# A change to a kernel

A Trainium2 kernel in Tile. Each change is traced through the code before it is run; then its result is given, and at the end why.

## The inputs

From the reference program:

~~~python
D_MODEL = 1024
BATCH = 1
SEQ = 2048
DEPTH = 1
CTX_LEN = 256
GRID_W = 64
W_CONV = D_MODEL
W_LRU = D_MODEL
LRU_BLOCKS = 8
LRU_BW = W_LRU // LRU_BLOCKS
CONV_A_WIDTH = 3
CONV_B_WIDTH = 4
LRU_C = 8.0
RMS_EPS = 1e-6
PROJ_WIDTHS = (W_CONV, W_CONV, W_CONV, W_CONV, W_LRU, W_LRU, D_MODEL, D_MODEL)
SPLIT_POINTS = tuple(int(v) for v in np.cumsum(PROJ_WIDTHS)[:-1])
D_IN = int(sum(PROJ_WIDTHS))
kernel_name = "hybrid_shortconv_rglru_dit_block"
_drawn_inputs = setup_inputs
def setup_inputs(seed: int = 0) -> dict:
    key = jax.random.key(seed)
    ks = jax.random.split(key, 20)
    f32 = jnp.float32
    nrm = lambda k, shape, s: jax.random.normal(k, shape, f32) * s
    x = nrm(ks[0], (BATCH, SEQ, D_MODEL), 1.0)
    c = nrm(ks[1], (BATCH, D_MODEL), 1.0)
    ctx = nrm(ks[2], (BATCH, CTX_LEN, D_MODEL), 1.0)
    c_ctx = nrm(ks[3], (D_MODEL,), 1.0)
    w_ada = nrm(ks[4], (DEPTH, D_MODEL, 3 * D_MODEL), D_MODEL ** -0.5)
    b_ada = nrm(ks[5], (DEPTH, 3 * D_MODEL), 0.02)
    norm_g = 1.0 + nrm(ks[6], (DEPTH, D_MODEL), 0.05)
    w_in = nrm(ks[7], (DEPTH, D_MODEL, D_IN), D_MODEL ** -0.5)
    conv3_w = nrm(ks[8], (DEPTH, CONV_A_WIDTH, W_CONV), CONV_A_WIDTH ** -0.5)
    conv4_w = nrm(ks[9], (DEPTH, CONV_B_WIDTH, W_LRU), CONV_B_WIDTH ** -0.5)
    conv4_b = nrm(ks[10], (DEPTH, W_LRU), 0.02)
    lru_wr = nrm(ks[11], (DEPTH, 2, LRU_BLOCKS, LRU_BW, LRU_BW), LRU_BW ** -0.5)
    lru_br = nrm(ks[12], (DEPTH, 2, W_LRU), 0.02)
    lru_wi = nrm(ks[13], (DEPTH, 2, LRU_BLOCKS, LRU_BW, LRU_BW), LRU_BW ** -0.5)
    lru_bi = nrm(ks[14], (DEPTH, 2, W_LRU), 0.02)
    a_pow = jax.random.uniform(ks[15], (DEPTH, 2, W_LRU), f32, 0.9, 0.999)
    base = a_pow ** (1.0 / LRU_C)
    lru_lambda = jnp.log(base) - jnp.log1p(-base)
    w_out_a = nrm(ks[16], (DEPTH, W_CONV, D_MODEL), W_CONV ** -0.5)
    w_out_b = nrm(ks[17], (DEPTH, W_LRU, D_MODEL), W_LRU ** -0.5)
    w_o = nrm(ks[18], (DEPTH, D_MODEL, D_MODEL), D_MODEL ** -0.5)
    final_g = 1.0 + nrm(ks[19], (D_MODEL,), 0.05)
    return {"x": x, "c": c, "ctx": ctx, "c_ctx": c_ctx, "w_ada": w_ada, "b_ada": b_ada,
            "norm_g": norm_g, "w_in": w_in, "conv3_w": conv3_w, "conv4_w": conv4_w,
            "conv4_b": conv4_b, "lru_wr": lru_wr, "lru_br": lru_br, "lru_wi": lru_wi,
            "lru_bi": lru_bi, "lru_lambda": lru_lambda, "w_out_a": w_out_a,
            "w_out_b": w_out_b, "w_o": w_o, "final_g": final_g}
def setup_inputs(seed=0):
    import zlib
    import numpy as np
    out = dict(_drawn_inputs(seed))
    spreads = {}
    factors = {'ctx': 10.762, 'lru_br': 26.868, 'lru_bi': 8.0}
    for name, (base, spread) in spreads.items():
        noise = np.random.default_rng([zlib.crc32(name.encode()), seed]).standard_normal(out[name].shape)
        drawn = base * np.exp(spread * noise) if base else spread * noise
        out[name] = __import__('jax').numpy.asarray(drawn.astype(out[name].dtype))
    for name, factor in factors.items():
        out[name] = (out[name] * factor).astype(out[name].dtype)
    return out
~~~

## The kernel

This version passes the check below.

~~~python
from contextlib import ExitStack
import concourse.bass as bass
import concourse.tile as tile
from concourse import mybir
from concourse._compat import with_exitstack
F32 = mybir.dt.float32
F32R = mybir.dt.float32r
AF = mybir.ActivationFunctionType
ALU = mybir.AluOpType
PSUM = bass.MemoryType.PSUM
P = 128
D = 1024
K = D // P
SEQ = 2048
CTX = 256
T = 512
NT = SEQ // T
ROW = 64
EPS = 1e-6
PARAMS = (("g", K), ("bada", 3 * K), ("w3", 3 * K), ("w4", 4 * K), ("b4", K), ("br", 2 * K),
          ("bi", 2 * K), ("lam", 2 * K), ("fg", K), ("c", K), ("cc", K))
NPAR = sum(n for _, n in PARAMS)
@with_exitstack
def trunk(ctx: ExitStack, tc: tile.TileContext, par, eye2, xT, ctxT, wada, wgate, crow, win, woa, wob, wo, lru, out):
    nc = tc.nc
    act, dve, pe = nc.scalar, nc.vector, nc.tensor
    A = act.activation
    def load(dst, src):
        nc.sync.dma_start(out=dst, in_=src)
    def stt(o, a, s, b, op0, op1, **kw):
        dve.scalar_tensor_tensor(o, a, s, b, op0=op0, op1=op1, **kw)
    M, AD, SU = ALU.mult, ALU.add, ALU.subtract
    ps = ctx.enter_context(tc.tile_pool(name="ps", bufs=6, space=PSUM))
    bd = ctx.enter_context(tc.tile_pool(name="bd", bufs=2, space=PSUM))
    cst = ctx.enter_context(tc.tile_pool(name="cst", bufs=1))
    big = ctx.enter_context(tc.tile_pool(name="big", bufs=4))
    wp = ctx.enter_context(tc.tile_pool(name="wp", bufs=2))
    def acc(name):
        return ps.tile([P, T], F32, tag="acc", name=name)
    h_dram = tc.dram_tile([2, P, K, T], F32, name="h_dram")
    pk_dram = tc.dram_tile([K, 2, P, 3, T], F32, name="pk_dram")
    yl_dram = tc.dram_tile([K, NT, P, T], F32, name="yl_dram")
    pa_dram = tc.dram_tile([K, NT, P, T], F32, name="pa_dram")
    ctx.enter_context(tc.manual_schedule())
    pr = cst.tile([P, NPAR], F32, name="pr")
    load(pr, par)
    eye = cst.tile([2, 2], F32, name="eye")
    load(eye, eye2)
    pv, o = {}, 0
    for nme, n in PARAMS:
        pv[nme] = pr[:, o:o + n]
        o += n
    def col(nme, j):
        return pv[nme][:, j:j + 1]
    ones = cst.tile([P, P], F32, name="ones")
    dve.memset(ones, 1.0)
    epsd = cst.tile([P, 1], F32, name="epsd")
    dve.memset(epsd, EPS)
    sc = cst.tile([P, K, 2], F32, name="sc")
    A(sc[:, :, 0], pv["c"], AF.Sigmoid)
    A(sc[:, :, 1], pv["cc"], AF.Sigmoid)
    dve.tensor_mul(sc[:, :, 0], sc[:, :, 0], pv["c"])
    dve.tensor_mul(sc[:, :, 1], sc[:, :, 1], pv["cc"])
    ns = cst.tile([P, 2 * K], F32, name="ns")
    hs = cst.tile([P, 2 * K], F32, name="hs")
    st = cst.tile([P, K, 2], F32, name="st")
    ab = cst.tile([P, 2, 2, K], F32, name="ab")
    gate = cst.tile([P, K], F32, name="gate")
    order = []
    for hf in range(2):
        for c in range(K):
            order += [win[4 * K + c], win[2 * K + c], win[c], win[K + c], win[3 * K + c]]
        order += [win[6 * K + d] for d in range(K)]
        order += [woa[d] for d in range(K)]
    for hf in range(2):
        order += [win[5 * K + c] for c in range(K)]
        order += [win[7 * K + d] for d in range(K)]
        order += [wob[d] for d in range(K)]
        order += [wo[d] for d in range(K)]
    raws, parts, special = {}, {}, {}
    def fetch(i):
        if i < len(order) and i not in raws:
            raws[i] = wp.tile([P, K, P], F32, tag="wr", name=f"wr{i}")
            load(raws[i], order[i])
    def split(i):
        if i >= len(order):
            return
        fetch(i)
        if i in special:
            hi, lo = special[i]()
        else:
            hi = wp.tile([P, K, P], F32R, tag="wh", name=f"wh{i}")
            lo = wp.tile([P, K, P], F32R, tag="wl", name=f"wl{i}")
        A(hi, raws[i], AF.Copy)
        dve.tensor_sub(lo, raws[i], hi)
        parts[i] = (hi, lo)
        fetch(i + 1)
    def gemm(dst, w, x, passes=(0, 1, 2), ks=range(K)):
        (wh, wl), (xh, xl) = w, x
        for j in passes:
            a, b = ((wh, xh), (wl, xh), (wh, xl))[j]
            for k in ks:
                pe.matmul(dst, a[:, k, :], b[:, k, :], start=j == 0 and k == 0, stop=j == 2 and k == K - 1)
    def unit(i, t, x, mid=None):
        a = acc(f"a{i}_{t}")
        if mid:
            gemm(a, parts[i], x[t], (0,))
            mid()
            gemm(a, parts[i], x[t], (1, 2))
        else:
            gemm(a, parts[i], x[t])
        return a
    def rsq(dst, ss, tmp):
        A(dst, ss, AF.Ln, bias=epsd, scale=1.0 / D)
        A(dst, dst, AF.Exp, scale=-0.5)
        stt(tmp, dst, -0.5 / D, dst, M, M)
        stt(tmp, ss, D * EPS, tmp, AD, M)
        stt(dst, tmp, 1.5, dst, AD, M)
    def bcast_sum(src):
        a = acc("ss")
        n = src.shape[-1]
        pe.matmul(a[:, :n], ones, src, start=True, stop=True)
        return a[:, :n]
    def pq(tag, name, dt=F32R):
        return big.tile([P, K, T], dt, tag=tag, name=name)
    def pair(tag, name):
        return [(pq(tag, f"{name}{t}h"), pq(tag, f"{name}{t}l")) for t in range(2)]
    lag = []
    def flush():
        while lag:
            lag.pop(0)()
    def put(dst, k, x):
        hi, lo = dst[0][:, k, :], dst[1][:, k, :]
        A(hi, x, AF.Copy)
        lag.append(lambda: dve.tensor_sub(lo, x, hi))
    def put_h(dst, k, x):
        hi, lo = dst[0][:, k, :], dst[1][:, k, :]
        b = ab[:, 0, 1, k:k + 1]
        A(hi, x, AF.Identity, bias=b)
        lag.append(lambda: stt(lo, x, b, hi, AD, SU))
    def mod(x, rs, k, v=0):
        stt(x, x, ab[:, v, 0, k:k + 1], rs, M, M)
    hT = pair("P", "hA")
    cxs = ExitStack()
    cx = cxs.enter_context(tc.tile_pool(name="cx", bufs=1))
    hc = cx.tile([P, K, CTX], F32, name="hc")
    xs = [pq("Q", f"xs{t}", F32) for t in range(2)]
    qt = pq("Q", "qt", F32)
    rss = [qt[:, 0, :], qt[:, 1, :], qt[:, 2, :CTX]]
    w23 = []
    def square(x, n, key, j):
        sq = qt[:, key:K:K - 1 - key, :n] if j == 0 else qt[:, 3 + 2 * (j % 2):5 + 2 * (j % 2), :n]
        A(sq, x[:, 2 * j:2 * j + 2, :], AF.Square)
        return sq
    def sums(x, n, key):
        s2 = square(x, n, key, 0)
        for j in range(1, K // 2):
            dve.tensor_add(s2, s2, square(x, n, key, j))
        dve.tensor_add(rss[key], rss[key], qt[:, K - 1, :n])
    def newton(key, n, b):
        tmp_, r = qt[:, K - 1, :n], rss[key]
        stt(tmp_, r, -0.5 / D, r, M, M)
        stt(tmp_, b, D * EPS, tmp_, AD, M)
        stt(r, tmp_, 1.5, r, AD, M)
    def hmod(t, *ks):
        for k in ks:
            mod(xs[t][:, k, :], rss[t], k)
    def hput(t, *ks):
        for k in ks:
            put_h(hT[t], k, xs[t][:, k, :])
    def los(n):
        for _ in range(n):
            lag.pop(0)()
    def rln(key, b):
        A(rss[key], b, AF.Ln, bias=epsd, scale=1.0 / D)
        A(rss[key], rss[key], AF.Exp, scale=-0.5)
    def hcmod(k):
        mod(hc[:, k, :], rss[2], k, 1)
        A(hc[:, k, :], hc[:, k, :], AF.Identity, bias=ab[:, 1, 1, k:k + 1])
    def wdest(j):
        def f():
            if not w23:
                w23.append(pq("Q", "w23"))
            return [w23[0][:, :, (2 * j + h) * P:(2 * j + h + 1) * P] for h in range(2)]
        return f
    def wdest4():
        w = pq("Q", "w4x")
        return w[:, :, 0:P], w[:, :, P:2 * P]
    special[2], special[3], special[4] = wdest(0), wdest(1), wdest4
    with tc.tile_pool(name="s0", bufs=1) as s0:
        wcs = {}
        def xload(t):
            for j in range(2):
                k = slice(j * K // 2, (j + 1) * K // 2)
                load(xs[t][:, k, :], xT[t, :, k, :])
        def wload(m, mid=None):
            wcs[m] = s0.tile([P, K, 4 * P], F32, tag="wc", name=f"wc{m}", bufs=2)
            for j in range(2):
                k = slice(j * K // 2, (j + 1) * K // 2)
                load(wcs[m][:, k, :], wada[m, :, k, :])
                if mid and j == 0:
                    xload(0)
        wload(0)
        wload(1, "x0")
        lam = pv["lam"]
        t0 = s0.tile([P, 2 * K], F32, name="t0")
        t1 = s0.tile([P, 2 * K], F32, name="t1")
        q = s0.tile([P, 2 * K], F32, name="q")
        stt(t0, lam, -1.0, lam, M, ALU.max)
        A(t0, t0, AF.Exp, scale=-1.0)
        dve.tensor_scalar(q, t0, 2.0, None, op0=AD)
        dve.reciprocal(q, q)
        dve.tensor_mul(q, q, t0)
        dve.tensor_mul(t0, q, q)
        dve.memset(t1, 1.0 / 19)
        for j in range(17, 0, -2):
            dve.tensor_mul(t1, t1, t0)
            dve.tensor_scalar(t1, t1, 1.0 / j, None, op0=AD)
        dve.tensor_mul(t1, t1, q)
        dve.tensor_scalar(q, lam, -1.0, 0.0, op0=M, op1=ALU.max)
        stt(t1, t1, 2.0, q, M, AD)
        dve.tensor_scalar(ns, t1, -8.0, None, op0=M)
        dve.tensor_scalar(hs, t1, 4.0, None, op0=M)
        rows = {}
        def matvec(m, ks=range(K)):
            if 0 in ks:
                rows[m] = acc(f"row{m}")[:2, :]
            for k in ks:
                pe.matmul(rows[m], sc[:, k, :], wcs[m][:, k, :], start=k == 0, stop=k == K - 1)
        def evac(m):
            r = rows[m]
            rows[m] = s0.tile([2, 4 * P], F32, tag="rows", name=f"rows{m}", bufs=2)
            A(rows[m], r, AF.Copy)
        def turn(m):
            mv = bd.tile([P, T], F32, tag="bd", name="mods")[:, :8].rearrange("p (a j v) -> p a j v", a=2, j=2)
            for a in range(2):
                for j in range(2):
                    q_ = (2 * a + j) * P
                    pe.matmul(mv[:, a, j, :], rows[m][:, q_:q_ + P], eye, start=True, stop=True)
            k = 2 * m
            for v in range(2):
                s_, b_ = ab[:, v, 0, k:k + 2], ab[:, v, 1, k:k + 2]
                dve.tensor_add(s_, mv[:, 0, :, v], pv["bada"][:, K + k:K + k + 2])
                dve.tensor_add(b_, mv[:, 1, :, v], pv["bada"][:, k:k + 2])
                stt(s_, s_, 1.0, pv["g"][:, k:k + 2], AD, M)
        matvec(0)
        wload(2)
        evac(0)
        sums(xs[0], T, 0)
        matvec(1, range(4))
        turn(0)
        matvec(1, range(4, 6))
        b0 = bcast_sum(rss[0])
        rln(0, b0)
        matvec(1, range(6, K))
        wload(3)
        fetch(0)
        fetch(1)
        load(hc, ctxT)
        xload(1)
        evac(1)
        newton(0, T, b0)
        matvec(2, range(5))
        turn(1)
        matvec(2, range(5, K))
        hmod(0, 0, 1)
        hput(0, 0, 1)
        hmod(0, 2, 3)
        evac(2)
        hput(0, 2, 3)
        los(4)
        matvec(3, range(4))
        turn(2)
        matvec(3, range(4, K))
        hmod(0, 4, 5)
        split(0)
        hput(0, 4, 5)
        los(2)
        split(1)
        evac(3)
        sums(hc, CTX, 2)
        aL, aG = acc("aL"), acc("aG")
        k6, k8 = range(6), range(6, K)
        def lg(p_, ks):
            for i, a in enumerate((aL, aG)):
                gemm(a, parts[i], hT[0], (p_,), ks)
        lg(0, k6)
        turn(3)
        hmod(0, 6, 7)
        hput(0, 6, 7)
        los(2)
    lg(1, k6)
    b2 = bcast_sum(rss[2])
    lg(0, k8)
    lg(1, k8)
    lg(2, range(K))
    for half in range(2):
        base = half * 7 * K
        ya = []
        with tc.tile_pool(name=f"lp{half}", bufs=1) as lp:
            def lt(tag, bufs=1, shape=(P, T), dt=F32):
                return lp.tile(list(shape), dt, tag=tag, name=tag, bufs=bufs)
            def scan(o, a, u, init):
                dve.tensor_tensor_scan(o, a, u, init, op0=M, op1=AD)
            wrs = {}
            def bd_fetch(c):
                if c < K:
                    wrs[c] = lt("br", 1, (P, 4, P))
                    load(wrs[c], lru[c])
            bd_fetch(0)
            def step(c):
                S = {}
                i0 = base + 5 * c
                def bd_split():
                    S["bw"] = lt("bh", 1, (P, 4, P), F32R), lt("bl", 1, (P, 4, P), F32R)
                    A(S["bw"][0], wrs[c], AF.Copy)
                    dve.tensor_sub(S["bw"][1], wrs[c], S["bw"][0])
                    bd_fetch(c + 1)
                def conv4(a, xc, r):
                    A(xc, a, AF.Identity, scale=col("w4", 2 * K + c), bias=col("b4", c))
                    av = a.rearrange("p (g r) -> p g r", r=r)
                    xv = xc.rearrange("p (g r) -> p g r", r=r)
                    stt(xv[:, :, 2:], av[:, :, :r - 2], col("w4", c), xv[:, :, 2:], M, AD)
                    stt(xv[:, :, 1:], av[:, :, :r - 1], col("w4", K + c), xv[:, :, 1:], M, AD)
                    stt(xv[:, :, :r - 1], av[:, :, 1:], col("w4", 3 * K + c), xv[:, :, :r - 1], M, AD)
                def split_x(xc):
                    n = xc.shape[-1]
                    xh, xl = lt("xh", 1, dt=F32R)[:, :n], lt("xl", 1, dt=F32R)[:, :n]
                    A(xh, xc, AF.Copy)
                    dve.tensor_sub(xl, xc, xh)
                    S["x"] = (xh, xl)
                def alloc_gates(t, n=T):
                    pk = lt("pk", 2, (P, 3, T))
                    S[t, 0] = [lt(x)[:, :n] for x in ("rf", "if", "af")]
                    S[t, 1] = [lt("rb")[:, :n], pk[:, 1, :n], pk[:, 0, :n]]
                    S[t] = pk
                def bdmm(t, d, n=T):
                    (bh, bl), (xh, xl) = S["bw"], S["x"]
                    S["g"] = g = []
                    p_ = bd.tile([P, T], F32, tag="bd", name="bdp") if n < T else None
                    for j in range(2):
                        if n < T:
                            q_ = p_[:, j * n:(j + 1) * n]
                        else:
                            q_ = bd.tile([P, T], F32, tag="bd", name="bdp")
                        for m, (w, v) in enumerate(((bh, xh), (bl, xh), (bh, xl))):
                            pe.matmul(q_, w[:, 2 * d + j, :], v, start=m == 0, stop=m == 2)
                        g.append(q_)
                def sig(t, d):
                    for q_, dst, b in zip(S["g"], S[t, d], ("br", "bi")):
                        A(dst, q_, AF.Sigmoid, bias=col(b, d * K + c))
                def decay(t):
                    for d in range(2):
                        r, i, a = S[t, d]
                        A(a, r, AF.Exp, scale=ns[:, d * K + c:d * K + c + 1])
                        A(r, r, AF.Tanh, scale=hs[:, d * K + c:d * K + c + 1])
                    for d in range(2):
                        A(S[t, d][0], S[t, d][0], AF.Sqrt)
                def drive(t, xc, d):
                    r, i, a = S[t, d]
                    dve.tensor_mul(i, i, xc)
                    stt(r, a, 1.0, r, AD, M)
                    dve.tensor_mul(i, i, r)
                def cx_gemm(w=None):
                    a = acc("ac")[:, :CTX]
                    for k in range(K):
                        pe.matmul(a, (raws[i0] if w is None else w)[:, k, :], hc[:, k, :], start=k == 0, stop=k == K - 1)
                    S["xcc"] = lt("xc", 2)[:, :CTX]
                    conv4(a, S["xcc"], CTX)
                    split_x(S["xcc"])
                def cx_bd():
                    alloc_gates("c", CTX)
                    for d in range(2):
                        bdmm("c", d, CTX)
                        sig("c", d)
                def cx_scan():
                    decay("c")
                    pk = S["c"]
                    drive("c", S["xcc"], 0)
                    r, i, a = S["c", 0]
                    scan(pk[:, 2, :CTX], a, i, 0.0)
                    dve.tensor_copy(st[:, c, 0:1], pk[:, 2, CTX - 1:CTX])
                    drive("c", S["xcc"], 1)
                    r, i, a = S["c", 1]
                    scan(i[:, ::-1], a[:, ::-1], i[:, ::-1], 0.0)
                    dve.tensor_copy(st[:, c, 1:2], i[:, 0:1])
                def conv_x(t, a):
                    S["xc", t] = lt("xc", 2)
                    conv4(a, S["xc", t], ROW)
                def gc(t, a):
                    S["gc", t] = lt("gc", 2)
                    A(S["gc", t], a, AF.Copy)
                def scans(t):
                    pk = S[t]
                    drive(t, S["xc", t], 0)
                    r, i, a = S[t, 0]
                    init = st[:, c, 0:1] if t == 0 else S[0][:, 2, T - 1:T]
                    scan(pk[:, 2, :], a, i, init)
                    drive(t, S["xc", t], 1)
                    if half == 0:
                        load(pk_dram[c, t], pk)
                    if t == 1:
                        dve.tensor_copy(st[:, c, 0:1], pk[:, 2, T - 1:T])
                        if half == 1:
                            for tt in (1, 0):
                                pk = S[tt]
                                init = st[:, c, 1:2] if tt else S[1][:, 1, 0:1]
                                scan(pk[:, 1, ::-1], pk[:, 0, ::-1], pk[:, 1, ::-1], init)
                                dve.tensor_add(pk[:, 2, :], pk[:, 2, :], pk[:, 1, :])
                                load(yl_dram[c, 2 + tt], pk[:, 2, :])
                            dve.tensor_copy(st[:, c, 1:2], S[0][:, 1, 0:1])
                def conv3(t, a):
                    cv = S["gc", t]
                    dve.tensor_mul(cv, a, cv)
                    y = S["y", t] = lt("cn", 2)
                    dve.tensor_scalar(y, cv, col("w3", K + c), None, op0=M)
                    cv_, yv = (z.rearrange("p (g r) -> p g r", r=ROW) for z in (cv, y))
                    stt(yv[:, :, 1:], cv_[:, :, :ROW - 1], col("w3", c), yv[:, :, 1:], M, AD)
                    stt(yv[:, :, :ROW - 1], cv_[:, :, 1:], col("w3", 2 * K + c), yv[:, :, :ROW - 1], M, AD)
                def gb(t, a):
                    dve.tensor_mul(S["y", t], S["y", t], a)
                def za(t, a):
                    sg = lt("sg", 2)
                    A(sg, a, AF.Sigmoid)
                    dve.tensor_mul(sg, sg, a)
                    dve.tensor_mul(S["y", t], S["y", t], sg)
                    flush()
                    if not ya:
                        ya.extend(pair("Q", f"ya{half}"))
                    put(ya[t], c, S["y", t])
                if half == 0 and c == 0:
                    split(2)
                    w0 = lt("pk", 2, (P, 3, T))[:, :2, :].rearrange("p a (b n) -> p (a b) n", n=P)
                    load(w0, order[0])
                    sums(xs[1], T, 1)
                    split(3)
                    load(h_dram[0], xs[0])
                    conv_x(0, aL)
                    bs = []
                    aV = unit(2, 0, hT, lambda: bs.append(bcast_sum(rss[1])))
                    b1 = bs[0]
                    A(rss[2], b2, AF.Ln, bias=epsd, scale=1.0 / D)
                    A(rss[1], b1, AF.Ln, bias=epsd, scale=1.0 / D)
                    A(rss[1], rss[1], AF.Exp, scale=-0.5)
                    A(rss[2], rss[2], AF.Exp, scale=-0.5)
                    newton(1, T, b1)
                    newton(2, CTX, b2)
                    gc(0, aG)
                    hmod(1, 0, 1)
                    hput(1, 0, 1)
                    for k in range(K):
                        hcmod(k)
                    split(4)
                    aB = unit(3, 0, hT)
                    cx_gemm(w0)
                    hmod(1, 2, 3, 4, 5, 6, 7)
                    hput(1, 2, 3, 4, 5, 6, 7)
                    bd_split()
                    aZ = unit(4, 0, hT)
                    cx_bd()
                    flush()
                    split_x(S["xc", 0])
                    load(h_dram[1], xs[1])
                    a = unit(0, 1, hT)
                    alloc_gates(0)
                    bdmm(0, 0)
                    cx_scan()
                    sig(0, 0)
                    conv3(0, aV)
                    gb(0, aB)
                    split(5)
                    conv_x(1, a)
                    a = unit(1, 1, hT)
                    bdmm(0, 1)
                    sig(0, 1)
                    split_x(S["xc", 1])
                    decay(0)
                    gc(1, a)
                    split(6)
                    za(0, aZ)
                    scans(0)
                    a = unit(2, 1, hT)
                    alloc_gates(1)
                    bdmm(1, 0)
                    sig(1, 0)
                    conv3(1, a)
                    a = unit(3, 1, hT)
                    bdmm(1, 1)
                    sig(1, 1)
                    decay(1)
                    gb(1, a)
                    a = unit(4, 1, hT)
                    scans(1)
                    za(1, a)
                    return
                if half == 0:
                    cx_gemm()
                a = unit(i0, 0, hT)
                bd_split()
                if half == 0:
                    cx_bd()
                conv_x(0, a)
                if half == 0:
                    cx_scan()
                split_x(S["xc", 0])
                flush()
                a = unit(i0, 1, hT)
                split(i0 + 2)
                conv_x(1, a)
                a = unit(i0 + 1, 0, hT)
                gc(0, a)
                alloc_gates(0)
                bdmm(0, 0)
                sig(0, 0)
                a = unit(i0 + 1, 1, hT)
                bdmm(0, 1)
                split(i0 + 3)
                gc(1, a)
                sig(0, 1)
                split_x(S["xc", 1])
                decay(0)
                a = unit(i0 + 2, 0, hT)
                conv3(0, a)
                scans(0)
                a = unit(i0 + 2, 1, hT)
                alloc_gates(1)
                bdmm(1, 0)
                split(i0 + 4)
                sig(1, 0)
                conv3(1, a)
                a = unit(i0 + 3, 0, hT)
                bdmm(1, 1)
                sig(1, 1)
                decay(1)
                gb(0, a)
                a = unit(i0 + 3, 1, hT)
                split(i0 + 5)
                gb(1, a)
                scans(1)
                a = unit(i0 + 4, 0, hT)
                za(0, a)
                a = unit(i0 + 4, 1, hT)
                split(i0 + 6)
                za(1, a)
            for c in range(K):
                step(c)
            flush()
        if half == 0:
            cxs.close()
        with tc.tile_pool(name=f"op{half}", bufs=1) as op:
            sgs, rst, xps = {}, {}, {}
            def xfetch(n):
                if half == 0 and n < 16:
                    xps[n] = op.tile([P, 2, T], F32, tag="xp", name=f"xp{n}", bufs=3)
                    load(xps[n], xT[2 + n % 8 // 4, :, 2 * (n % 4):2 * (n % 4) + 2, :])
            xfetch(0)
            xfetch(1)
            i0 = base + 5 * K
            for n in range(2 * K):
                d, t = n // 2, n % 2
                a = unit(i0 + d, t, hT)
                if t:
                    split(i0 + d + 2)
                s = sgs[d, t] = op.tile([P, T], F32, tag="sm", name="sm", bufs=16)
                A(s, a, AF.Sigmoid)
                if half == 0 and n < 8:
                    tt, x = 2 + n // 4, xps.pop(n)
                    if n % 4 == 0:
                        rst[tt] = op.tile([P, T], F32, tag=f"ss{tt}", name=f"ss{tt}")
                    for j in range(2):
                        if n % 4 == 0 and j == 0:
                            A(rst[tt], x[:, 0, :], AF.Square)
                        else:
                            A(x[:, j, :], x[:, j, :], AF.Square)
                            dve.tensor_add(rst[tt], rst[tt], x[:, j, :])
                    xfetch(n + 2)
                if half == 0 and n in (8, 10):
                    tt = 2 + (n - 8) // 2
                    rsq(rst[tt], bcast_sum(rst[tt]), op.tile([P, T], F32, tag="tm", name="tm2"))
            if half == 0:
                hN = pair("P", "hB")
            i0 = base + 6 * K
            for n in range(2 * K):
                d, t = n // 2, n % 2
                a = unit(i0 + d, t, ya)
                if t:
                    split(i0 + d + 2)
                s = sgs[d, t]
                dve.tensor_mul(s, s, a)
                load(pa_dram[d, 2 * half + t], s)
                if half == 0 and n < 8:
                    x, tt = xps.pop(8 + n), n // 4
                    for j in range(2):
                        k = 2 * (n % 4) + j
                        mod(x[:, j, :], rst[2 + tt], k)
                        put_h(hN[tt], k, x[:, j, :])
                    flush()
                    xfetch(n + 10)
        if half == 0:
            hT = hN
    bp = ctx.enter_context(tc.tile_pool(name="bp", bufs=1))
    tail = []
    def w4(name):
        return bp.tile([P, 2, T], F32, tag="w4", name=name, bufs=8)
    def tmp(name):
        return bp.tile([P, T], F32, tag="tp", name=name, bufs=7)
    LAST = ((1, 0, T), (0, 0, T // 2), (0, T // 2, T // 2))
    lds, ldq = [], []
    for half in (1, 0):
        h2 = slice(2 * half, 2 * half + 2)
        lds += [yl_dram[d, h2].rearrange("t p n -> p t n") for d in range(K)]
        lds += [pa_dram[d, h2].rearrange("t p n -> p t n") for d in range(K)]
        if half == 1:
            lds += [xT[h2, :, d, :].rearrange("t p n -> p t n") for d in range(K)]
        else:
            lds += [xT[t, :, 2 * j:2 * j + 2, n:n + m] for t, n, m in LAST for j in range(4)]
    def ld_fetch():
        if lds:
            src = lds.pop(0)
            x = bp.tile([P, 2, T], F32, tag="ld", name="ld", bufs=2)[:, :, :src.shape[-1]]
            load(x, src)
            ldq.append(x)
    def ld():
        x = ldq.pop(0)
        ld_fetch()
        return x
    def norm_out(zt, ss, n, dsts):
        rsq(ss, bcast_sum(ss), tmp("tm3")[:, :n])
        out_jobs = []
        for d in range(K):
            def job(d=d):
                z = zt(d)
                stt(z, z, col("fg", d), ss, M, M)
                if dsts(d):
                    load(*dsts(d))
            out_jobs.append(job)
        return out_jobs
    for half in (1, 0):
        base = 14 * K + (1 - half) * 4 * K
        yb = pair("Q" if half else "P", f"yb{half}")
        if half == 1:
            ld_fetch()
            cb = w4("cb")
            cv = cb.rearrange("p t n -> p (t n)")
            sb = w4("sb")
            sv = sb.rearrange("p t n -> p (t n)")
            load(cv, crow.broadcast_to([P, D]))
            A(sv, cv, AF.Sigmoid)
            dve.tensor_mul(cv, cv, sv)
        for c in range(K):
            if half == 1:
                wg = w4("wg").rearrange("p t n -> p (t n)")
                load(wg, wgate[c])
            yl = ld()
            for t in range(2):
                a = unit(base + c, t, hT)
                if t:
                    split(base + c + 2)
                flush()
                s = tmp("sz")
                A(s, a, AF.Sigmoid)
                dve.tensor_mul(s, s, a)
                dve.tensor_mul(s, s, yl[:, t, :])
                put(yb[t], c, s)
                if half == 1 and t == 0:
                    stt(wg, wg, 1.0, cv, M, M, accum_out=gate[:, c:c + 1])
                if tail:
                    tail.pop(0)()
        flush()
        while tail:
            tail.pop(0)()
        if half == 1:
            dve.tensor_add(gate, gate, pv["bada"][:, 2 * K:])
        sgs, pks = {}, {}
        def pk_fetch(n):
            if half == 1 and n < 2 * K:
                pks[n] = [tmp("pk") for _ in range(3)]
                for j in range(3):
                    load(pks[n][j], pk_dram[n // 2, 1 - n % 2, :, j, :])
        pk_fetch(0)
        i0 = base + K
        for n in range(2 * K):
            d, t = n // 2, n % 2
            if t == 0:
                sgs[d] = w4("smb")
            a = unit(i0 + d, t, hT)
            if t:
                split(i0 + d + 2)
            A(sgs[d][:, t, :], a, AF.Sigmoid)
            if half == 1:
                pk_fetch(n + 1)
                ab_, ub, hf = pks.pop(n)
                dve.tensor_tensor_scan(ub[:, ::-1], ab_[:, ::-1], ub[:, ::-1], st[:, d, 1:2], op0=M, op1=AD)
                dve.tensor_copy(st[:, d, 1:2], ub[:, 0:1])
                dve.tensor_add(hf, hf, ub)
                load(yl_dram[d, 1 - t], hf)
        mg = pair("P" if half else "Q", f"mg{half}")
        i0 = base + 2 * K
        for d in range(K):
            pa = ld()
            for t in range(2):
                a = unit(i0 + d, t, yb)
                if t:
                    split(i0 + d + 2)
                flush()
                s = tmp("mgt")
                dve.tensor_mul(s, sgs[d][:, t, :], a)
                dve.tensor_add(s, s, pa[:, t, :])
                put(mg[t], d, s)
        flush()
        i0 = base + 3 * K
        zs = {}
        if half == 1:
            hT = pair("Q", "hC")
            hxs = {}
            def hx_fetch(n):
                if n < 2 * K:
                    hxs[n] = tmp("hx")
                    load(hxs[n], h_dram[n // K, :, n % K, :])
            ssq = [tmp(f"ssq{t}") for t in range(2)]
            hx_fetch(0)
            hx_fetch(1)
            for d in range(K):
                xt = ld()
                z = zs[d] = w4("z")
                for t in range(2):
                    n = 2 * d + t
                    a = unit(i0 + d, t, mg)
                    if t:
                        split(i0 + d + 2)
                    stt(z[:, t, :], a, gate[:, d:d + 1], xt[:, t, :], M, AD)
                    flush()
                    hx = hxs.pop(n)
                    put_h(hT[n // K], n % K, hx)
                    hx_fetch(n + 2)
                    if d == 0:
                        A(ssq[t], z[:, t, :], AF.Square)
                    else:
                        s = tmp("sqt")
                        A(s, z[:, t, :], AF.Square)
                        dve.tensor_add(ssq[t], ssq[t], s)
            flush()
            def start(t, zs=zs, ssq=ssq):
                tail.extend(norm_out(
                    lambda d: zs[d][:, t, :], ssq[t], T,
                    lambda d: (out[d, :, (2 + t) * T:(3 + t) * T], zs[d][:, t, :])))
            tail.append(lambda: (start(0), start(1)))
        else:
            for j in range(K):
                def dest(j=j):
                    if "w" not in zs:
                        zs["w"] = [pq("P", f"wo{n}") for n in range(4)]
                    q_ = slice((j % 4) * P, (j % 4 + 1) * P)
                    return [zs["w"][2 * h + j // 4][:, :, q_] for h in range(2)]
                if j >= 2:
                    special[i0 + j] = dest
            for t, n0, n in LAST:
                ss = tmp("ss")[:, :n]
                sl = slice(n0, n0 + n)
                for d in range(K):
                    if d % 2 == 0:
                        xt = ld()
                        if n0 == 0:
                            zs[t, d // 2] = w4("z")
                    z = zs[t, d // 2][:, d % 2, sl]
                    a = acc("ao")[:, :n]
                    gemm(a, parts[i0 + d], [v[:, :, sl] for v in mg[t]])
                    if t:
                        split(i0 + d + 2)
                    stt(z, a, gate[:, d:d + 1], xt[:, d % 2, :], M, AD)
                    if d == 0:
                        A(ss, z, AF.Square)
                    else:
                        s = tmp("sqt")[:, :n]
                        A(s, z, AF.Square)
                        dve.tensor_add(ss, ss, s)
                    if tail:
                        tail.pop(0)()
                def begin(t=t, n0=n0, n=n, ss=ss, sl=sl):
                    tail.extend(norm_out(
                        lambda d: zs[t, d // 2][:, d % 2, sl], ss, n,
                        lambda d: d % 2 and (
                            out[d - 1:d + 1, :, t * T + n0:t * T + n0 + n].rearrange("d p n -> p d n"),
                            zs[t, d // 2][:, :, sl])))
                tail.append(begin)
            while tail:
                tail.pop(0)()
def kernel(**inputs):
    import numpy as _np
    import concourse.bacc as _bacc
    import concourse.tile as _tile
    from concourse import mybir as _mybir
    from concourse.bass_utils import run_bass_kernel_spmd as _run
    g = {k: _np.asarray(v) for k, v in inputs.items()}
    def cols(v):
        return v.reshape(-1, P).T
    def blocks(w):
        return w.reshape(K, P, -1, P).transpose(2, 1, 0, 3)
    par = _np.concatenate([cols(v) for v in (
        g["norm_g"], g["b_ada"], g["conv3_w"], g["conv4_w"], g["conv4_b"], g["lru_br"], g["lru_bi"],
        g["lru_lambda"], g["final_g"], g["c"], g["c_ctx"])], axis=1)
    wa = g["w_ada"][0]
    ss = wa[:, :2 * D].reshape(K, P, 2, 4, 2 * P)[:, :, ::-1].transpose(3, 1, 0, 2, 4).reshape(4, P, K, 4 * P)
    lw = _np.stack([g["lru_wr"][0], g["lru_wi"][0]], axis=1)
    feed = {
        "par": par,
        "eye2": _np.eye(2, dtype=_np.float32),
        "xT": g["x"][0].reshape(NT, T, K, P).transpose(0, 3, 2, 1),
        "ctxT": g["ctx"][0].reshape(CTX, K, P).transpose(2, 1, 0),
        "wada": ss,
        "wgate": wa[:, 2 * D:].T.reshape(K, P, D),
        "crow": g["c"].reshape(1, D),
        "win": blocks(g["w_in"][0]),
        "woa": blocks(g["w_out_a"][0]),
        "wob": blocks(g["w_out_b"][0]),
        "wo": blocks(g["w_o"][0]),
        "lru": lw.transpose(2, 3, 0, 1, 4).reshape(K, P, 4, P),
    }
    feed = {k: _np.ascontiguousarray(v) for k, v in feed.items()}
    nc = _bacc.Bacc("TRN2", target_bir_lowering=False, num_devices=1)
    args = [nc.dram_tensor(k, v.shape, _mybir.dt.from_np(v.dtype), kind="ExternalInput").ap()
            for k, v in feed.items()]
    o = nc.dram_tensor("outT", (K, P, SEQ), F32, kind="ExternalOutput").ap()
    with _tile.TileContext(nc) as tc:
        trunk(tc, *args, o)
    r = _run(nc, [feed], core_ids=[0])
    y = r.results[0]["outT"]
    return _np.ascontiguousarray(y.reshape(D, SEQ).T).reshape(1, SEQ, D)
~~~

## The check

Each version is built for the chip and then run in the instruction-level simulator with its race detector on. The run must end, and the outputs must be finite and agree with the reference within bounds. A version can fail by a data race, a semaphore race, a deadlock, NaN or inf, wrong values, a read of memory that it has not written, or a refusal by the build. The simulator fills memory that was never written with NaN and refuses most reads of bytes that still belong to an earlier tile. Tile gives a tile its slot at its first write; tiles of one tag take their slots in the order in which the code first writes them, while other ready work may be reordered; a deadlock over slots is found when the kernel is built. The race detector takes semaphore waits and drains, with what follows from them, as order. Queue order serves between TensorE's matmuls and transposes, except in the row-tile case below; on another engine it does not order a compute instruction's write after an earlier compute instruction's read, whatever the distance. It also counts as data races, when nothing orders them, two engines on one PSUM bank and 32-partition quadrant, reads included; two matmuls from different row tiles of one tiling mode into one bank and quadrant; and two Pool instructions in which different Q7 cores both read or both write the same 16 partitions, the cores being counted from each operand's start partition. A wait on an engine's compute instruction covers its earlier compute instructions. Most reads of SBUF or PSUM bytes last written under another tensor's name are refused, padding included.

## Change 1, to the kernel above

~~~diff
--- before.py
+++ after.py
@@ -374,7 +374,6 @@
                         bdmm("c", d, CTX)
                         sig("c", d)
                 def cx_scan():
-                    decay("c")
                     pk = S["c"]
                     drive("c", S["xcc"], 0)
                     r, i, a = S["c", 0]
@@ -419,15 +418,20 @@
                     stt(yv[:, :, :ROW - 1], cv_[:, :, 1:], col("w3", 2 * K + c), yv[:, :, :ROW - 1], M, AD)
                 def gb(t, a):
                     dve.tensor_mul(S["y", t], S["y", t], a)
-                def za(t, a):
-                    sg = lt("sg", 2)
+                def zs(t, a):
+                    sg = S["sg", t] = lt("sg", 2)
                     A(sg, a, AF.Sigmoid)
+                def zp(t, a):
+                    sg = S["sg", t]
                     dve.tensor_mul(sg, sg, a)
                     dve.tensor_mul(S["y", t], S["y", t], sg)
                     flush()
                     if not ya:
                         ya.extend(pair("Q", f"ya{half}"))
                     put(ya[t], c, S["y", t])
+                def za(t, a):
+                    zs(t, a)
+                    zp(t, a)
                 if half == 0 and c == 0:
                     split(2)
                     w0 = lt("pk", 2, (P, 3, T))[:, :2, :].rearrange("p a (b n) -> p (a b) n", n=P)
@@ -436,6 +440,7 @@
                     split(3)
                     load(h_dram[0], xs[0])
                     conv_x(0, aL)
+                    bd_split()
                     bs = []
                     aV = unit(2, 0, hT, lambda: bs.append(bcast_sum(rss[1])))
                     b1 = bs[0]
@@ -455,7 +460,6 @@
                     cx_gemm(w0)
                     hmod(1, 2, 3, 4, 5, 6, 7)
                     hput(1, 2, 3, 4, 5, 6, 7)
-                    bd_split()
                     aZ = unit(4, 0, hT)
                     cx_bd()
                     flush()
@@ -464,31 +468,33 @@
                     a = unit(0, 1, hT)
                     alloc_gates(0)
                     bdmm(0, 0)
+                    decay("c")
+                    conv_x(1, a)
+                    sig(0, 0)
+                    split(5)
                     cx_scan()
-                    sig(0, 0)
                     conv3(0, aV)
                     gb(0, aB)
-                    split(5)
-                    conv_x(1, a)
                     a = unit(1, 1, hT)
                     bdmm(0, 1)
                     sig(0, 1)
                     split_x(S["xc", 1])
+                    split(6)
                     decay(0)
                     gc(1, a)
-                    split(6)
-                    za(0, aZ)
-                    scans(0)
                     a = unit(2, 1, hT)
                     alloc_gates(1)
                     bdmm(1, 0)
                     sig(1, 0)
+                    scans(0)
                     conv3(1, a)
                     a = unit(3, 1, hT)
                     bdmm(1, 1)
                     sig(1, 1)
+                    zs(0, aZ)
                     decay(1)
                     gb(1, a)
+                    zp(0, aZ)
                     a = unit(4, 1, hT)
                     scans(1)
                     za(1, a)
@@ -501,6 +507,7 @@
                     cx_bd()
                 conv_x(0, a)
                 if half == 0:
+                    decay("c")
                     cx_scan()
                 split_x(S["xc", 0])
                 flush()
~~~

### Trace

1. Diff, in order.
- `cx_scan` loses `decay("c")`, which writes `af`, `rf`, `rb` and `pk[:,0]` of the context gates.
- `za` becomes `zs` (ACT sigmoid into tag `sg`, 2 slots) plus `zp` (products, `flush`, `put` into `ya`).
- First step: `bd_split()` (tags `bh`, `bl`, `br`) moves from after `hput(1, ...)` to just after `conv_x(0, aL)`.
- First step, later part: `decay("c")`, `conv_x(1, a)`, `sig(0, 0)` and `split(5)` now stand before `cx_scan()`. `split(6)` precedes `decay(0)`. `scans(0)` follows `sig(1, 0)`. `zs(0, aZ)` and `zp(0, aZ)` surround `decay(1)`.
- General step: `decay("c")` is placed immediately before `cx_scan()`.

2. The `decay` removal. Both callers of `cx_scan` now call `decay("c")` first. Are its inputs written by then? `cx_bd()` runs `sig("c", 0)` and `sig("c", 1)` before both. In the general step only `conv_x(0, a)` intervenes. The data reads are covered.

3. Names. `zs` is a local function of `step`, while the later `zs = {}` belongs to `trunk`. `zp` reads `S["sg", t]`, which `zs` of the same t stores. No name is missing.

4. Early `bd_split()`. It reads `wrs[0]`, loaded by `bd_fetch(0)` before `step(0)`. `bh` and `bl` have no earlier tile, and the load of `wrs[1]` into the single `br` slot comes after both readers of `wrs[0]`. This closes.

5. PSUM `acc`, 6 slots. In first-write order: aL, aG, b2, aV, b1, aB, ac, aZ, a(0,1), a(1,1), a(2,1), a(3,1), a(4,1). The longer-lived aZ ends at `zp(0, aZ)`, before `unit(4, 1)`. At `unit(0, 1)` the live ones are aV, aB, aZ and the new one, 4 tiles. At `unit(3, 1)` they are aZ and a(3,1), since `conv3(1, a)` has read a(2,1). There is room. `bd` tiles also close: each `bdmm` pair is read by its `sig` before the next `bdmm`.

6. Tag `xc`, `lt("xc", 2)`, 2 slots. First written are:
- X0, by `conv_x(0, aL)`
- Xc, by `cx_gemm(w0)` as `S["xcc"]`
- X1, by `conv_x(1, a)`

Is either old tile finished when X1 is first written? X0 is still read by `drive(0, S["xc", 0], 0)` in `scans(0)`, far below. Xc is read by `drive("c", S["xcc"], 0)` and `drive("c", S["xcc"], 1)` in `cx_scan()`. Before the change `cx_scan()` stood above `conv_x(1, a)`, so Xc's slot was free. Now it stands below, so three live tiles want two slots.

7. Could the engines get round this? The body runs under `tc.manual_schedule()`, which points to issue in code order. X1's first write is ACT's `A(xc, a, AF.Identity, ...)`. It must wait for DVE's `drive("c", ...)`. DVE meets the three `stt` calls of this same `conv4` first, and they wait for that ACT write. ACT waits on a later DVE instruction, and DVE waits on ACT: a cycle. Freeing X0 instead needs `scans(0)`, later still.

8. Tags `rf` and `if`, 1 slot each. `sig(0, 0)` first writes the new `rf` and `if`. The context's `rf` and `if` are still read by `drive("c", S["xcc"], 0)` and the first scan in `cx_scan()`, now below. DVE also reaches the subtraction of `split(5)` before `cx_scan`, and that waits for ACT's copy `A(hi, raws[i], AF.Copy)`, queued behind `sig(0, 0)`. A second cycle stands here, independent of the `xc` one.

9. `scans(0)` after `sig(1, 0)`. The `rf` and `if` of t=0 are used in `drive(0, S["xc", 0], 0)` below the first write of the t=1 tiles in the same single slot. Again the release lies later in code than the write that needs it. On the engines alone the DVE work ahead of `scans(0)` needs only ACT work placed before `sig(1, 0)`, so this one might not close a queue cycle. It still asks for an unavailable slot in code order.

10. Remaining places. `sg`: `zs(0, aZ)` and the t=1 sigmoid need two slots, and two exist. `cn`: y of t=0 and t=1 are both live until `zp(0, aZ)`, again two in two. `gc`: two in two. `ya` is allocated at its first `zp`, after `w4x` and `xs` have had their reads in code order. Nothing there comes earlier than step 7.

11. Weighing. Steps 6 and 7 are met first and hold on every run that keeps code order. Slot waits guard the overwrite, so stale data or a race is not expected to appear first. A scheduler free to delay `conv_x(1, a)` would escape, but the manual schedule speaks against it. The forecast is a slot deadlock, found when the kernel is built.

Verdict before the run: it deadlocks (chance of passing: 4 in 100).

### Result

The version deadlocked.

~~~text
DeadlockException: Deadlock detected!
Tile wr7_694 (needed by I-695, InstDMACopy from kernel.py::29) is waiting for a slot of tag 'wr' of pool 'wp' (bufs=2); all of that tag's slots are held by wr5_460, wr6_633.
Tile xc_622 (needed by I-623, InstActivation from kernel.py::320) is waiting for a slot of tag 'xc' (without tag= or offset=, a tile's tag is its name) of pool 'lp0' (bufs=2); all of that tag's slots are held by xc_387, xc_496.
Tile bdp_676 (needed by I-677, InstMatmult from kernel.py::347) is waiting for a slot of tag 'bd' of pool 'bd' (bufs=2); all of that tag's slots are held by bdp_608, bdp_612.
If the tiles on a line above must be live at the same time, raise bufs= for their tag or give some of them another tag.
  line 831, in kernel: with _tile.TileContext(nc) as tc:
~~~

## Trying a fix

Steps 6 to 8 found it. `xc_622` is X1, while `xc_387` (X0) and `xc_496` (Xc) hold both slots. `bdp_676` waits behind the blocked `sig(0, 0)`, and `wr7_694` behind `split(5)`. With these tags and `bufs`, placing `cx_scan()` before these writes breaks both cycles. Step 9's order gets the same cure.

~~~diff
--- before.py
+++ after.py
@@ -470,8 +470,8 @@
                     bdmm(0, 0)
                     decay("c")
+                    cx_scan()
                     conv_x(1, a)
                     sig(0, 0)
                     split(5)
-                    cx_scan()
                     conv3(0, aV)
                     gb(0, aB)
@@ -486,6 +486,6 @@
                     alloc_gates(1)
                     bdmm(1, 0)
+                    scans(0)
                     sig(1, 0)
-                    scans(0)
                     conv3(1, a)
                     a = unit(3, 1, hT)
~~~

Xc and the context's `rf` and `if` now have their last reads before X1 and the new gates are written, and the same holds for t=1. `scans(0)` only passes ACT work, so no engine's own order changes there. No tile is added: `sg`, `cn` and `gc` stay at two of two, `acc` under six. The remaining risk is a fault hidden in the early `bd_split()` or the late `zp(0, aZ)`. Both appear to close, so a pass is expected. Chance of passing: 91 in 100.

The patched version passed the check.

The run confirms that these two moves let the build finish and the check pass; the patched version was not run on a chip. The patch cures the fault for the check. It gives up having `conv_x(1, a)`, `sig(0, 0)` and `split(5)` ahead of `cx_scan()`, but keeps them ahead of `conv3(0, aV)`. No run tested either hunk alone, so the need for moving `scans(0)` is not proven.

## Why change 1 failed

The rule comes from how slots are given: a tile takes its slot at its first write, and while all slots of its tag are held it cannot do so until an older tile of that tag has had its last use. A build cannot finish when that last use stands, in its engine's queue, behind work that waits on the new write. Before the change `cx_scan()` stood above `conv_x(1, a)` and `sig(0, 0)`, and `scans(0)` above `sig(1, 0)`.

On a chip. The build stops while the instructions are being ordered, so no program exists and nothing reaches a chip.

The trace in hindsight. Steps 6 and 7 decided it. Step 8's `rf`/`if` cycle is in the code but masked by the earlier ACT write; the patched version removes both with one move.

False is step 10: `ya` comes "after `w4x` and `xs` have had their reads". `unit(4, 1, hT)` reads `w4x` after the first `zp`; only the `hi` tile of `ya[0]` is written there, since `put` leaves `lo` to the next `flush`, and it can take the slot of `xs[1]` or `qt`.

Step 7 rested partly on a guess about `manual_schedule()`; a stop on exactly this ACT write supports it. The patched version places `scans(0)` before `sig(1, 0)`, but no engine's own order changes there, so its pass supports step 9's doubt that this order closes a queue cycle.

To carry over. When a manually scheduled change moves a tile's first write above the last read of an older tile of its tag, count the slots. Then check whether the engine that must release one has earlier queued work waiting on that write or on anything behind it.
